# A change to a kernel

A Trainium2 kernel in raw Bass. Each change is traced through the code before it is run; then its result is given, and at the end why.

## The inputs

From the reference program:

~~~python
D_MODEL = 1024
BATCH = 1
SEQ = 256
DEPTH = 1
HEAD_DIM = 64
N_DIFF_HEADS = D_MODEL // 2 // (2 * HEAD_DIM)
DIFF_WIDTH = N_DIFF_HEADS * 2 * HEAD_DIM
N_DIL_HEADS = D_MODEL // 2 // HEAD_DIM
DIL_WIDTH = N_DIL_HEADS * HEAD_DIM
MIX_WIDTH = DIFF_WIDTH + DIL_WIDTH
DIL_PATTERNS = ((128, 1), (512, 4), (2048, 16))
N_BUCKETS = 32
REL_MAX_DIST = 1024
Q_BLOCK = 128
N_EXPERTS = 16
EC_K = 2
D_FF = 256 * ((8 * D_MODEL // 3 + 255) // 256)
NORM_EPS = 1e-6
SUBLN_EPS = 1e-5
NEG = -1e30
DEPTH_2 = 2
GRID_W = 64
CTX_LEN = 256
N_MIXERS = 3
ROPE_THETA = 10000.0
LN_EPS = 1e-5
RMS_EPS = 1e-6
D_FF_2 = 4 * D_MODEL
MLA_HEADS = 8
MLA_Q_RANK = 512
MLA_KV_RANK = 256
MLA_NOPE = 128
MLA_ROPE = 64
MLA_V = 128
NA_HEADS = 16
NA_HEAD_DIM = D_MODEL // NA_HEADS
NA_WIN_ROWS = 8
NA_WIN_COLS = 16
GQA_HEAD_DIM = 128
GQA_Q_HEADS = D_MODEL // GQA_HEAD_DIM
GQA_KV_HEADS = GQA_Q_HEADS // 4
GQA_GROUP = GQA_Q_HEADS // GQA_KV_HEADS
_drawn_inputs = setup_inputs
def setup_inputs(seed=0):
    out = dict(first_inputs(seed))
    for name, value in second_inputs(seed + 1).items():
        if name != "x":
            out[name + "_2"] = value
    return out
def setup_inputs(seed=0):
    import zlib
    import numpy as np
    out = dict(_drawn_inputs(seed))
    spreads = {}
    factors = {'lam_q1': 3.134,
     'lam_q2': 8.0,
     'subln_g': 4.225,
     'norm2_g': 3.586,
     'norm_f_g': 2.85,
     'mla_q_norm_2': 8.0,
     'mla_kv_norm_2': 8.0,
     'na_b_qkv_2': 8.0,
     'na_rpb_2': 8.0}
    for name, (base, spread) in spreads.items():
        noise = np.random.default_rng([zlib.crc32(name.encode()), seed]).standard_normal(out[name].shape)
        drawn = base * np.exp(spread * noise) if base else spread * noise
        out[name] = __import__('jax').numpy.asarray(drawn.astype(out[name].dtype))
    for name, factor in factors.items():
        out[name] = (out[name] * factor).astype(out[name].dtype)
    return out
~~~

## The kernel

This version passes the check below. Parts that the changes do not touch are left out, as marked.

~~~python
from contextlib import ExitStack
import numpy as np
import concourse.bass as bass
from concourse import mybir
F32 = mybir.dt.float32
ALU = mybir.AluOpType
ACT = mybir.ActivationFunctionType
AX = mybir.AxisListType
P = 128
D = 1024
KC = D // P
S = 256
# ... lines 13 to 18 left out
CAP = 2 * S // N_EXPERTS
D_FF = 2816
# ... lines 21 to 35 left out
C_ID, C_FLIP, C_MASK, C_ROPE, C_IOTA, C_ALL = 0, 128, 256, 512, 768, 800
# ... lines 37 to 80 left out
def build(nc, A):
    ctx = ExitStack()
    with nc.Block(no_gpsimd_drain=True) as block, ctx:
# ... lines 84 to 87 left out
        ps = ctx.enter_context(nc.psum_tensor("ps", [P, 8, 512], F32))
# ... lines 89 to 99 left out
        e_own = sem("moe_own")
        scp = sb("scp", [KC, 32])
        ident = cst[:, C_ID:C_ID + P]
# ... lines 103 to 245 left out
        class Pass(Run):
# ... lines 247 to 249 left out
            def part(self, i):
# ... lines 251 to 273 left out
            def ev(self, eng, on):
                for i, j in enumerate(self.jobs):
                    if j.on == on:
                        eng.wait_ge(job_done.sem, self.base + (i // self.per + 1) * self.per)
                        j.evac(self.part(i)).then_inc((job_act if on == "act" else job_dve).sem, 1)
# ... lines 279 to 310 left out
        class TurnedProducts:
# ... lines 312 to 378 left out
            def combine(self, dve, g):
# ... lines 380 to 382 left out
                def two(y):
# ... lines 384 to 404 left out
        def to_act(out, scale=1.0, bias=0.0, cols=None):
            return lambda bank: nc.scalar.activation(out, bank if cols is None else bank[:, 0:cols],
                                                     ACT.Identity, bias=bias, scale=scale)
        def to_dve(out, scale=None, bias=None, cols=None):
            def go(bank):
                b = bank if cols is None else bank[:, 0:cols]
                if scale is None and bias is None:
                    return nc.vector.tensor_copy(out, b)
                if bias is None:
                    return nc.vector.tensor_scalar(out, b, scale, None, ALU.mult)
                if scale is None:
                    return nc.vector.tensor_scalar(out, b, bias, None, ALU.add)
                return nc.vector.tensor_scalar(out, b, scale, bias, ALU.mult, ALU.add)
            return go
        def turn(i, out, scale=None, bias=None, cols=None):
            if i % 2 == 0:
                return to_act(out, 1.0 if scale is None else scale, 0.0 if bias is None else bias, cols), "act"
            return to_dve(out, scale, bias, cols), "dve"
        def transposes(n, src, dst, scale=None, bias=None):
            jobs = []
            for c in range(n):
                mms = [((P, t * P, t * P + P), src(t, c), ident, True, True, True, None) for t in range(NT)]
                ev, on = turn(c, dst(c), scale and scale(c), bias and bias(c), S)
# ... lines 428 to 431 left out
        class Attention:
# ... lines 433 to 445 left out
            def pe_units(self, pe):
                def scores(u):
                    if u >= 2:
                        pe.wait_ge(exp_done.sem, self.b["e"] + u - 1)
                    for lo, hi, lhsT, rhs, start, stop in self.units[u]["scores"]:
                        last = nc.tensor.matmul(ps[:, self.bank + u % 2, lo:hi], lhsT, rhs, start=start, stop=stop,
                                                skip_group_check=True)
                    last.then_inc(score_done.sem, 1)
                def turn_over(u):
# ... lines 455 to 458 left out
                    for t in range(nt):
                        for c in range(nk):
                            col = (c * nt + t) * P
                            last = nc.tensor.transpose(ps[:, self.bank + 2, col:col + P],
                                                       self.probs[:, u % 2, (t * nk + c) * P:(t * nk + c + 1) * P], ident)
# ... lines 464 to 491 left out
            def act_units(self, act):
                for u, unit in enumerate(self.units):
# ... lines 494 to 508 left out
            def dve_units(self, dve, own, tally):
# ... lines 510 to 517 left out
                def results(u):
# ... lines 519 to 521 left out
                    for t in range(unit["nt"]):
                        out = unit["out"](t)
                        o = 256 * (u % 2) + t * P
                        part = ps[:, self.bank + 3, o:o + out.shape[1]]
                        if unit.get("minus") is not None:
                            dve.wait_ge(out_done.sem, self.b["o"] + u)
                            last = nc.vector.scalar_tensor_tensor(out, part, inv[:, t:t + 1], out, ALU.mult, ALU.add)
                        else:
                            last = nc.vector.tensor_scalar(out, part, inv[:, t:t + 1], None, ALU.mult)
                    last.then_inc(out_done.sem, 1)
                top(0)
                for u, unit in enumerate(self.units):
# ... lines 534 to 556 left out
        class PairAttention:
# ... lines 558 to 572 left out
            def pe(self, pe, free):
                last_u = len(self.units) - 1
                def scores(u):
                    if u >= 2:
                        pe.wait_ge(self.top, 2 * (u - 1))
                    for b, lo, hi, lhsT, rhs, start, stop in self.units[u]["scores"]:
                        last = nc.tensor.matmul(ps[:, 2 * (u % 2) + b, lo:hi], lhsT, rhs, start=start, stop=stop,
                                                skip_group_check=True)
                    last.then_inc(self.scored, 1)
                def turn_over(u):
                    for b in range(2):
# ... lines 584 to 587 left out
                        for c in range(4):
                            last = nc.tensor.transpose(ps[:, 4 + i % self.TURNS, c * P:c * P + P],
                                                       self.probs[:, u % self.PROBS, b, c * P:c * P + P], ident)
                        last.then_inc(self.turned, 1)
                def times_values(j):
# ... lines 593 to 595 left out
                    for out, lhsT, rhs, start, stop in self.pairs[j]["values"](ps[:, 7, 256 * (j % 2):256 * (j % 2) + S],
                                                                               self.probsT[j % 2]):
                        last = nc.tensor.matmul(out, lhsT, rhs, start=start, stop=stop, skip_group_check=True)
# ... lines 599 to 611 left out
            def copy(self, act, u, b):
                i = 2 * u + b
                act.wait_ge(self.turned, i + 1)
                j, t = divmod(u, self.per)
# ... lines 616 to 619 left out
                return nc.scalar.activation(dst, src, ACT.Identity)
            def act(self, act):
                for u in range(len(self.units) + 1):
                    if u < len(self.units):
                        for b in range(2):
# ... lines 625 to 628 left out
                            nc.scalar.activation(probs, probs, ACT.Exp, bias=self.column(0, u, b), scale=-1.0,
# ... lines 630 to 655 left out
        class HeadPairs:
# ... lines 657 to 670 left out
            def pe(self, pe):
                n = len(self.units)
                def scores(u):
                    if u >= 2:
                        pe.wait_ge(self.exped, 2 * (u - 1))
                    for b, lo, hi, lhsT, rhs, start, stop in self.units[u]:
                        last = nc.tensor.matmul(ps[:, 2 * (u % 2) + b, lo:hi], lhsT, rhs, start=start, stop=stop,
                                                skip_group_check=True)
                    last.then_inc(self.scored, 1)
                def turn_over(u):
                    for b in range(2):
# ... lines 682 to 685 left out
                        for c in range(4):
                            last = nc.tensor.transpose(ps[:, 4 + i % self.TURNS, c * P:c * P + P],
                                                       self.probs[:, u % self.PROBS, b, c * P:c * P + P], ident)
                        last.then_inc(self.turned, 1)
                def times_values(j):
# ... lines 691 to 693 left out
                    for b in range(2):
                        for c in range(4):
                            last = nc.tensor.matmul(ps[:, 6 + j % 2, S * b:S * b + S], self.values(2 * j + b, c),
                                                    self.probsT[j % 2][:, b, c, :], start=(c == 0), stop=(c == 3),
                                                    skip_group_check=True)
# ... lines 699 to 708 left out
            def act(self, act):
                for u in range(len(self.units) + 1):
# ... lines 711 to 720 left out
                    if u >= 1:
                        j, t = divmod(u - 1, NT)
                        for b in range(2):
# ... lines 724 to 727 left out
                            nc.scalar.activation(self.probsT[j % 2][:, b, :, t * P:t * P + P],
                                                 ps[:, 4 + i % self.TURNS, :].rearrange("p (c q) -> p c q", c=4),
                                                 ACT.Identity).then_inc(self.copied, 1)
# ... lines 731 to 752 left out
        class FirstAttention:
# ... lines 754 to 767 left out
            def pe(self, pe):
                def scores(u):
# ... lines 770 to 772 left out
                    for t in range(NT):
                        for b in range(2):
                            rows = slice(HD * b, HD * b + HD)
                            last = nc.tensor.matmul(ps[:, b, t * S:t * S + S], qkT[rows, q, t * P:(t + 1) * P], qkT[rows, k, :],
                                                    start=True, stop=True, skip_group_check=True)
                    last.then_inc(self.scored, 1)
                def turn_over(u):
                    for b, i in enumerate(self.turns[u]):
# ... lines 781 to 783 left out
                        for c in range(2):
                            for t in range(NT):
                                at = t * S + c * P
                                last = nc.tensor.transpose(ps[:, 2 + i % 2, (c * NT + t) * P:(c * NT + t) * P + P],
                                                           self.probs[u % 3][:, b, at:at + P], ident)
                        last.then_inc(self.turned, 1)
                def times_values(u):
# ... lines 791 to 793 left out
                    for out, lhsT, rhs, start, stop in self.units[u]["values"](ps[:, 4 + u % 2, 0:S], self.probsT[u % 2]):
                        last = nc.tensor.matmul(out, lhsT, rhs, start=start, stop=stop, skip_group_check=True)
# ... lines 796 to 810 left out
            def act(self, act, between):
                n = len(self.units)
                for u in range(n + 1):
                    if u < n:
                        for b in range(2):
                            for t in range(NT):
# ... lines 817 to 820 left out
                                nc.scalar.activation(probs, probs, ACT.Exp, bias=self.columns(0, u, 2 * b + t, 1), scale=-1.0,
                                                     accum_out=self.columns(1, u, 2 * b + t, 1)).then_inc(self.exped, 1)
                    if u >= 1:
                        for b, i in enumerate(self.turns[u - 1]):
# ... lines 825 to 827 left out
                            nc.scalar.activation(self.probsT[(u - 1) % 2][:, b, :, :].rearrange("p c q -> p (c q)"),
                                                 ps[:, 2 + i % 2, :], ACT.Identity).then_inc(self.copied, 1)
                    between(act, u)
            def dve(self, dve):
                n = len(self.units)
                for u in range(n + 1):
# ... lines 834 to 852 left out
                    for b in range(2):
                        for t in range(NT):
                            part = self.probs[u % 3][:, b, t * S:t * S + S]
                            inv = self.columns(2, u, 2 * b + t, 1)
                            if b and unit["lam"] is not None:
                                whole = self.probs[u % 3][:, 0, t * S:t * S + S]
                                dve.wait_ge(self.scaled, 4 * u + t + 1)
                                last = nc.vector.scalar_tensor_tensor(whole, part, inv, whole, ALU.mult, ALU.add)
                            else:
                                last = nc.vector.tensor_scalar(part, part, inv, None, ALU.mult)
# ... lines 863 to 877 left out
        def rms_act(act, acts, dves, srcs, junk, at):
            for i, src in enumerate(srcs):
# ... lines 880 to 947 left out
        def plan_ada(layer, lo, hi):
            for i in range(lo, hi):
                half, k = divmod(i, KC)
# ... lines 951 to 963 left out
        def ada_jobs(layer, half, rows):
            jobs = []
            for b in range(2):
                chunk = 24 * half + 12 * b
                mms = [((P, P * c, P * c + P), rows[:, b, P * c:P * c + P], ident, True, True, True, None) for c in range(3)]
# ... lines 969 to 993 left out
        for lo, hi in ((3, 6), (6, 8), (0, 3)):
# ... lines 995 to 1033 left out
        cjobs = [Job([((P, 0, P), vrow[:, 0, :], ident, True, True, True, None)], to_dve(vcol[:, 0:P], cols=P), "dve"),
                 Job([((P, 0, V_ALL - P), vrow[0:V_ALL - P, 1, :], ident[0:V_ALL - P, 0:V_ALL - P], True, True, True, None)],
# ... lines 1036 to 1041 left out
        run_h = Run(transposes(KC, lambda t, c: h[:, t, c * P:(c + 1) * P], lambda c: hT[:, c, :],
                               scale=lambda c: vc(V_N1 + c)))
# ... lines 1044 to 1053 left out
        def value_jobs():
            jobs = []
            for n, lo in enumerate((1024, 2560)):
# ... lines 1057 to 1090 left out
        def _(sp):
# ... lines 1092 to 1099 left out
            src = bass.AP(tensor=table_dram.tensor, offset=table_dram.offset, ap=[[0, P], [1, 12 * 512]])
            sp.dma_start(table_rows, src).then_inc(t1, 16)
            sp.wait_ge(t1, 32)
            src = bass.AP(tensor=table_rows.tensor, offset=table_rows.offset + P - 1, ap=[[12 * 512 - 1, P], [512, 12], [1, WIN]])
# ... lines 1104 to 1106 left out
        def _(act):
# ... lines 1108 to 1130 left out
            nc.scalar.activation(h[:, 1, :], x[:, 1, :], ACT.Identity, scale=small[:, 1:2]).then_inc(a1.sem, a1("h1"))
            run_h.ev(act, "act")
            load_rows(rows[5:], later_loaded)
            for i, name in enumerate(("lam_q1", "lam_k1", "lam_q2", "lam_k2")):
# ... lines 1135 to 1137 left out
            nc.scalar.activation(small[:, 44:60], vcol[:, V_C:V_C + 16], ACT.Exp, scale=-1.0)\
# ... lines 1139 to 1201 left out
        def row_out(row, bank, eng):
            src = ps[:, bank, 0:ADA_W]
            return nc.scalar.activation(row, src, ACT.Identity) if eng == "act" else nc.vector.tensor_copy(row, src)
# ... lines 1205 to 1221 left out
        @block.sync
        def _(sp):
            feed(sp)
        @block.scalar
        def _(act):
            att1.act(act, between)
        @block.vector
        def _(dve):
            dve.wait_ge(win_loaded, 16)
            att1.dve(dve)
        early.close()
        gate_d = A["w_gate"].rearrange("l e k f -> (l e k) f")
        up_d = A["w_up"].rearrange("l e k f -> (l e k) f")
        down_d = A["w_down"].rearrange("l e k f -> (l e k) f")
# ... lines 1236 to 1243 stand in the diff
            return rows[:, c:c + n, :], n * D
        def mla_sources():
            dq = A["mla_w_dq_2"].rearrange("l (k p) f -> p (l k) f", p=P)
            uq = A["mla_w_uq_2"].rearrange("l (k p) f -> p (l k) f", p=P)
            return {"dq": [(dq[:, 4 * i:4 * i + 4, :], 4 * Q_RANK) for i in range(2)],
                    "dkv": [(A["mla_w_dkv_2"].rearrange("l (k p) f -> p (l k) f", p=P), KC * (KV_RANK + ROPE))],
                    "uq": [(uq[:, 2 * i:2 * i + 2, :], 2 * MLA_HEADS * (NOPE + ROPE)) for i in range(2)],
                    "ukv": [(A["mla_w_ukv_2"][0, k * P:(k + 1) * P, :], 2 * D) for k in range(2)]}
        def plan_mla(ids, *names):
            for name in names:
                if name == "o":
                    ids["o"] = plan_square(A["mla_w_o_2"].rearrange("l (k p) f -> p (l k) f", p=P))
                elif name in ("o0", "o1", "o2"):
                    lo = 3 * int(name[1])
# ... lines 1258 to 1264 left out
        def ctx_mlp_piece(w, m, q):
            if w == 1:
                rows = A["mlp_w1_2"][0, 2 * P * q:2 * P * (q + 1), bass.ds(m * D, D)]
                return rows.rearrange("(k p) f -> p k f", p=P), 2 * D
            return mlp_piece(0, 2, m * 4 + q)
        def mlp_piece(layer, w, g):
            if w == 1:
                return A["mlp_w1_2"][layer].rearrange("(k p) f -> p k f", p=P)[:, :, bass.ds(g * (2 * P), 2 * P)], KC * 2 * P
            return A["mlp_w2_2"][layer, bass.ds(g * (2 * P), 2 * P), :].rearrange("(k p) f -> p k f", p=P), 2 * D
# ... lines 1274 to 1281 left out
        def plan_expert(e):
            for i in range(PIECES):
# ... lines 1284 to 1296 left out
        for d in range(2):
            for i in range(PIECES):
# ... lines 1299 to 1332 left out
        def load_gate(eng, n, gate):
            eng.wait_ge(gate_stored, 32 if n < 2 else 64)
            eng.dma_start(gate[:, :], gate_rows[n:n + 1, :].partition_broadcast(P).rearrange("q o d -> q (o d)"))\
# ... lines 1336 to 1338 left out
        xe = sb("xe", [KC, CAP], keep)
# ... lines 1340 to 1351 left out
        ahead = sb("first_expert", [EARLY, D_FF], mid)
# ... lines 1353 to 1357 left out
        xe_ready, e_add = sem("xe_ready"), sem("moe_added")
        run_ada = Run(ada_jobs(0, 0, rows0[:, 0:2, :]) + ada_jobs(0, 1, rows0[:, 2:4, :]), (0, 1, 6, 7))
        run_m = Run(transposes(DIFF_HEADS, lambda t, c: mix[:, t, c * P:(c + 1) * P], lambda c: hT[:, c, :],
                               scale=lambda c: scol[:, c:c + 1]), (0, 1))
        def out_jobs():
            jobs = []
            for t in range(NT):
                for half in range(2):
                    mms = [((P, 0, 512), hT[:, k, t * P:(t + 1) * P], sq_at(id_out, k, 512 * half, 512 * half + 512),
                            k == 4, k == 3, False, id_out[k][0]) for k in (4, 5, 6, 7, 0, 1, 2, 3)]
                    part = x[:, t, 512 * half:512 * half + 512]
                    jobs.append(Job(mms, lambda bank, part=part: nc.vector.tensor_tensor(part, bank, part, ALU.add),
                                    "dve", [id_out[k][0] for k in (0, 3, 6)] if (t, half) == (1, 1) else ()))
            return jobs
        def turned_jobs():
            jobs = []
            for t in range(NT):
                for b in range(2):
                    mms = [((P, c * P, c * P + P), h[:, t, (4 * b + c) * P:(4 * b + c + 1) * P], ident, True, True, True, None)
                           for c in range(4)]
                    dst = hT[:, 4 * b:4 * b + 4, t * P:(t + 1) * P]
                    def ev(bank, b=b, dst=dst):
                        src = bank.rearrange("p (c s) -> p c s", c=4)
                        return nc.vector.tensor_copy(dst, src) if b else nc.scalar.activation(dst, src, ACT.Identity)
# ... lines 1382 to 1394 left out
        run_at = Run([Job([((16, t * P, t * P + P), aff[:, t, :], ident, True, True, True, None) for t in range(NT)],
                          lambda bank: nc.vector.tensor_copy(affT[0:16, :], bank[0:16, 0:S]), "dve")], (6,))
        run_st = Run([Job([((P, t * 16, t * 16 + 16), affT[0:16, t * P:(t + 1) * P], ident[0:16, 0:16], True, True, True, None)
# ... lines 1398 to 1403 left out
        def gathered(bank):
            gain = vcol[:, V_N2:V_N2 + KC].rearrange("p (c o) -> p c o", o=1).to_broadcast([P, KC, CAP])
            return nc.vector.tensor_tensor(xe[:, :, :], bank[:, 0:KC * CAP].rearrange("p (c s) -> p c s", c=KC), gain, ALU.mult)
        def first_gathered(bank):
            gain = vcol[:, V_N2:V_N2 + KC].rearrange("p (q b o) -> p q b o", b=2, o=1).to_broadcast([P, 4, 2, CAP])
            return nc.vector.tensor_tensor(xe[:, :, :].rearrange("p (q b) s -> p q b s", b=2),
# ... lines 1410 to 1414 left out
        run_g = Run([Job([((P, b * P, b * P + P), picked[:, b * P:b * P + P], ident, True, True, True, None) for b in range(2)],
# ... lines 1416 to 1467 left out
        def _(act):
# ... lines 1469 to 1503 left out
            nc.scalar.activation(picked[:, :], ps[:, 4, 0:2 * P], ACT.Identity).then_inc(a2.sem, a2("picked"))
            run_g.ev(act, "act")
        @block.vector
        def _(dve):
# ... lines 1508 to 1525 left out
            for i in (1, 4):
                part = modc[:, 0, 8 * i:8 * i + 8, :]
                link(dve, nc.vector.tensor_scalar(part, part, 1.0, None, ALU.add))
# ... lines 1529 to 1578 left out
            nc.vector.memset(small[:, 61:62], 0.0).then_inc(e_add, 2)
# ... lines 1580 to 1582 left out
        def one_plus(dve, i):
            part = modc[:, 1, 8 * i:8 * i + 8, :]
            link(dve, nc.vector.tensor_scalar(part, part, 1.0, None, ALU.add))
        ln_loaded = Count(sem("ln_loaded"))
        streams = (x, cx)
        def modulated(layer, which, s, dst, off=0):
            y = streams[s]
            return transposes(KC, lambda t, c: y[:, t, c * P:(c + 1) * P], lambda c: dst[:, c, off:off + S],
                              scale=lambda c: mod(layer, which + 1, c, s), bias=lambda c: mod(layer, which, c, s))
        def gate_jobs(layer, which, s, gB, on=None):
            jobs = []
            for half in range(2):
                mms = [((P, c * P, c * P + P), mod(layer, which, 4 * half + c, s).to_broadcast([P, P]), ident,
# ... lines 1596 to 1599 left out
        def row_jobs(col, dst):
            jobs = []
            for half in range(2):
                mms = [((P, c * P, c * P + P), vc(col + 4 * half + c).to_broadcast([P, P]), ident, True, True, False, None)
# ... lines 1604 to 1607 left out
        def load_ln(act, which, layer, lnb):
            for i, g in enumerate("gb"):
# ... lines 1610 to 1612 left out
        def gated(bank, part, gate):
            link(nc.vector, nc.vector.tensor_tensor(bank, bank, gate, ALU.mult))
            return nc.vector.scalar_tensor_tensor(part, part, ALPHA, bank, ALU.mult, ALU.add)
        def square_jobs(oT, where, s, gB):
            jobs = []
            for t in range(NT):
                for half in range(2):
                    mms = [((P, 0, 512), oT[:, k, t * P:(t + 1) * P], sq_at(where, k, 512 * half, 512 * half + 512),
                            k == 0, k == KC - 1, False, where[k][0]) for k in range(KC)]
                    part = streams[s][:, t, 512 * half:512 * half + 512]
                    gate = gB[:, 512 * half:512 * half + 512]
                    jobs.append(Job(mms, lambda bank, part=part, gate=gate: gated(bank, part, gate), "dve",
                                    sorted({n for n, _ in where.values()}) if (t, half) == (1, 1) else ()))
            return jobs
        class LatentAttention:
            def __init__(self, s, ids, buf, banks):
# ... lines 1629 to 1649 left out
                queries_turned = transposes(4, lambda t, c: cq[:, t, c * P:(c + 1) * P], lambda c: cqT[:, c, :],
                                            scale=lambda c: vc(V_QN + c))
                latents_turned = transposes(2, lambda t, c: ckv[:, t, c * P:(c + 1) * P], lambda c: ckvT[:, c, :],
                                            scale=lambda c: vc(V_KVN + c)) \
# ... lines 1654 to 1658 left out
                def spread(i, out, scale=None, cols=None):
                    if s:
                        return turn(i, out, scale, None, cols)
                    return to_act(out, 1.0 if scale is None else scale, 0.0, cols), "act"
# ... lines 1663 to 1702 left out
                if s == 0:
                    units = []
                    for j in range(MLA_HEADS // 2):
                        for t in range(NT):
                            sc = []
                            for b in range(2):
                                for n, keys in enumerate((kTc, kT)):
                                    sc.append((b, n * S, n * S + S, qT[:, 2 * j + b, t * P:(t + 1) * P], keys[:, 2 * j + b, :],
                                               n == 0, False))
                            for n, rot in enumerate((kpeTc, kpeT)):
# ... lines 1713 to 1736 left out
            def rope(self, dve, y, groups, table, t, scratch):
# ... lines 1738 to 1745 left out
                for i, (z, n) in enumerate(((x1, 0), (x2, 1), (x1, 1), (x2, 0))):
# ... lines 1747 to 1819 left out
            def tokens_dve(self, dve):
                cq, ckv, kpe, a, v = self.buf["cq"], self.buf["ckv"], self.buf["kpe"], self.a, self.v
                def invert(i, width, squares, var, root):
                    dve.wait_ge(a.sem, a.at(squares))
                    part = small[:, i:i + 2]
                    nc.vector.tensor_scalar(part, part, 1.0 / width, 1e-6, ALU.mult, ALU.add).then_inc(v.sem, v(var))
                    dve.wait_ge(a.sem, a.at(root))
                    link(dve, nc.vector.reciprocal(part, part))
# ... lines 1828 to 1878 left out
        eg = hg = hgT = ye
# ... lines 1880 to 1918 left out
        for t in range(NT):
            for half in range(2):
                mms = [((P, 0, 512), buf["hT"][:, k, t * P:(t + 1) * P], ctx_w("nv", k, 512 * half, 512), k == 0, k == KC - 1,
                        False, ids_c[f"nv{k // 2}"]) for k in range(KC)]
                def ev(bank, t=t, half=half):
                    part = slice(512 * half, 512 * half + 512)
                    return nc.vector.tensor_tensor(cx[:, t, part], bank, vbc[:, part], ALU.add)
                jobs.append(Job(mms, ev, "dve"))
        run_nv = Pass(jobs, CB, 1, nv_used)
        ca = Steps(sem("ctx_act"), ["ln_sd", "ln_sd2"])
        cv = Steps(sem("ctx_dve"), ["ln_var", "ln_done", "ln_var2", "ln_done2"])
        moe_used = sem("moe_piece_used")
        UNITS = [(2, i) for i in (3, 6, 9, 12, 15)] + [(3, i) for i in (2, 5, 8)]
        gs_ready = sem("gs_ready")
        own_ready, weighed_ready, gathered_out = \
            sem("own_ready"), sem("weighed_ready"), sem("moe_gathered")
        e_tr2 = sem("moe_tr2")
        e_exp, e_h, e_tr, e_trA, e_trV = (sem(f"moe_{n}") for n in ("exp", "h", "tr", "trA", "trV"))
        e_yA, e_yV, e_sc = sem("moe_yA"), sem("moe_yV"), sem("moe_scattered")
        c_used, c_relu, c_square, c_added = \
            sem("ctx_mlp_used"), sem("ctx_relu"), sem("ctx_square"), sem("ctx_mlp_added")
        GATE, REST, UP = 0, 1, 2
# ... lines 1941 to 1949 stand in the diff
                                     start=(k == 0), stop=(k == KC - 1))
                for j in range(4):
                    two = w[:, :, 16 + 2 * min(j, 2):18 + 2 * min(j, 2)]
                    last = nc.tensor.matmul(ps[32 * j:32 * j + 32, REST, 256 * up:256 * up + 256], xe[:, k, :], two,
                                            start=(k == 0 and not up), stop=(k == KC - 1), skip_group_check=True)
                last.then_inc(moe_used, 1)
                used(i)
                between(i)
            pe.wait_ge(e_h, e * 2 + 1)
            for i in range(4):
                last = nc.tensor.transpose(ps[:, 3, P * i:P * i + P], hg[:, i:512:4], ident)
            last.then_inc(e_tr, 1)
            pe.wait_ge(e_trA, e + 1)
            for i in range(2 * KC, PIECES):
                w = piece(i)
                if i == 2 * KC + 3:
                    pe.wait_ge(e_h, e * 2 + 2)
                    for n in range(2):
                        last = nc.tensor.transpose(ps[:, REST, P * n:P * n + P], hg[:, 512 + n:768:2], ident)
                    last.then_inc(e_tr2, 1)
                elif i == 2 * KC + 5:
                    pe.wait_ge(e_trV, e + 1)
                c0 = 3 * (i - 2 * KC)
                for half in range(2):
                    for c in range(c0, min(c0 + 3, FCH)):
                        j = c % 4
                        if c < 16:
                            at = P * (c % 4) + 32 * (c // 4)
                        else:
                            at = P * (4 + c % 2) + 32 * ((c - 16) // 2)
                        last = nc.tensor.matmul(ps[32 * j:32 * j + 32, GATE if half else UP, :], hgT[:, at:at + 32],
                                                w[:, (c - c0) * D + 512 * half:(c - c0) * D + 512 * half + 512],
                                                start=(c < 4), stop=(c >= FCH - 4))
                last.then_inc(moe_used, 1)
                used(i)
                between(i)
                if i == 2 * KC + 1:
                    pe.wait_ge(weighed_ready, e + 1)
                    for (_, lo, hi), lhsT, rhs, start, stop, _, _ in gather_mms(lambda t: chosen[:, t, :], 0):
                        nc.tensor.matmul(ps[:, 3, lo:hi], lhsT, rhs, start=start, stop=stop)
                    for t in range(NT):
                        last = nc.tensor.transpose(ps[:, 3, S + t * P:S + t * P + P],
                                                   weighed[:, t, :, :].rearrange("p j s -> p (j s)"), ident)
                    last.then_inc(gathered_out, 1)
            pe.wait_ge(gs_ready, e + 1)
            pe.wait_ge(xe_ready, e + 2)
            pe.wait_ge(e_yA, e + 1)
            pe.wait_ge(e_yV, e + 1)
            for t in range(NT):
                for half in range(2):
                    last = nc.tensor.matmul(ps[:, 2 * t + half, :], gs[:, t * P:(t + 1) * P],
# ... lines 2001 to 2007 stand in the diff
            nc.scalar.activation(hgT[:, 0:512], ps[:, 3, :], ACT.Identity, scale=0.5).then_inc(e_trA, 1)
            if beside:
                beside(act)
# ... lines 2011 to 2023 stand in the diff
            gathered(ps[:, 3, :]).then_inc(xe_ready, 1)
            nc.vector.tensor_copy(gs[:, :], ps[:, 3, S:2 * S]).then_inc(gs_ready, 1)
            if beside:
                beside(dve)
            dve.wait_ge(moe_used, e * PIECES + PIECES)
            nc.vector.tensor_copy(ye[:, 512:1024], ps[:, GATE, :]).then_inc(e_yV, 1)
            for t in range(NT):
                dve.wait_ge(e_sc, e * 2 + (t + 2))
                nc.vector.tensor_tensor(x[:, t, :], ps[:, 2 * t:2 * t + 2, :].rearrange("p b f -> p (b f)"),
                                        x[:, t, :], ALU.add).then_inc(e_add, 1)
        @block.tensor
        def _(pe):
            def attention_front(pe):
                lat.run_q.finished(pe)
# ... lines 2038 to 2096 left out
            def straight(e):
# ... lines 2098 to 2103 left out
                def used(i):
                    if (e, i) in moe_ids:
                        released[moe_ids[e, i]] = (moe_used, e * PIECES + i + 1)
# ... lines 2107 to 2109 left out
            with pe.Fori(0, PAIRS) as m:
                for d in range(2):
                    def piece(i):
                        return slot(pairs.arrived(pe, m, pair_at[d, i]), SLOT)
                    def used(i):
                        pairs.uses(pair_at[d, i], moe_used, (LEAD + d) * PIECES + i + 1, 2 * PIECES)
                    def mlp_part(i):
# ... lines 2117 to 2121 left out
                        if d == 0:
                            if q == 0:
                                pe.wait_ge(c_added, m + 1)
                            for k in range(2):
                                for fc in range(KC):
                                    last = nc.tensor.matmul(ps[:, CB[fc // 2], S * (fc % 2):S * (fc % 2) + S],
                                                            w[:, k, fc * P:(fc + 1) * P], buf["hT"][:, 2 * q + k, :],
                                                            start=(q == 0 and k == 0 and fc % 2 == 0),
                                                            stop=(q == 3 and k == 1), skip_group_check=True)
                        else:
                            if q == 0:
                                pe.wait_ge(c_square, m * 4 + 4)
                            for t in range(NT):
                                for half in range(2):
                                    for fc in range(2):
                                        last = nc.tensor.matmul(ps[:, CB[2 * t + half], :],
# ... lines 2138 to 2140 left out
                                                                skip_group_check=True)
# ... lines 2142 to 2153 left out
        def _(pool):
# ... lines 2155 to 2157 left out
            with pool.Fori(0, N_EXPERTS) as e:
                pool.wait_ge(gathered_out, e + 1)
                nc.gpsimd.tensor_copy(chosen[:, :, :], sel[:, :, bass.ds(e + 1, 1), :].rearrange("p t o s -> p t (o s)"))
                nc.gpsimd.tensor_copy(own[:, :, 0:CAP], sel[:, :, bass.ds(e, 1), :].rearrange("p t o s -> p t (o s)"))
                nc.gpsimd.tensor_copy(own[:, :, CAP:CAP + 1], aff[:, :, bass.ds(e, 1)]).then_inc(own_ready, 1)
                pool.wait_ge(own_ready, e + 1)
                for t in range(NT):
                    mine = own[:, t, 0:CAP].rearrange("p (o s) -> p o s", o=1).to_broadcast([P, 4, CAP])
                    gate = own[:, t, CAP:CAP + 1].rearrange("p (o s) -> p o s", o=1).to_broadcast([P, 4, CAP])
                    last = nc.gpsimd.tensor_tensor(weighed[:, t, :, :], mine, gate, ALU.mult)
                last.then_inc(weighed_ready, 1)
        @block.scalar
        def _(act):
            nc.scalar.activation(small[:, 63:64], zeros[:, 0:1], ACT.Identity).then_inc(e_sc, 1)
# ... lines 2172 to 2279 left out
        def _(act):
            nc.scalar.activation(small[:, 60:61], zeros[:, 0:1], ACT.Sqrt)
            act.wait_ge(e_add, 2 * N_EXPERTS + 1)
            nc.scalar.activation(gB[:, :], x[:, 0, :], ACT.Square, accum_out=inv_f[:, 0:1]).then_inc(af.sem, af("sq0"))
            act.wait_ge(e_add, 2 * N_EXPERTS + 2)
# ... lines 2285 to 2292 left out
        def _(dve):
            link(dve, nc.vector.tensor_tensor(fold[:, 0, :], vcol[:, V_NF:V_NF + 8],
                                              modc[:, 0, 8:16, 0:1].rearrange("p c o -> p (c o)"), ALU.mult))
            dve.wait_ge(e_add, 2 * N_EXPERTS + 2)
# ... lines 2297 to 2302 left out
            for t in range(NT):
                last = nc.vector.tensor_scalar(diag[:, t, :], ident, inv_f[:, t:t + 1], None, ALU.mult)
# ... lines 2305 to 2354 left out
        def mlp(name, layer, s, ids, banks_free, input_normed, prefetch=None, beside=None, tail=None, finish=None, mixed=None):
# ... lines 2356 to 2412 left out
            def _(pe):
# ... lines 2414 to 2420 left out
                def first(g):
# ... lines 2422 to 2430 left out
                    for n in (0, 1, 6, 4, 3, 5, 2) if g == 0 else range(7):
# ... lines 2432 to 2449 left out
                        for k in range(4):
                            last = nc.tensor.matmul(ps[:, bank + b, at * P:at * P + P], lhs[:, k, :], rhs[:, k, :],
                                                    start=(k == 0), stop=(k == 3), skip_group_check=True)
                    last.then_inc(first_done.sem, 1)
                    released[ids[1, g]] = (first_done.sem, fb + g + 1)
                def product(n, g):
# ... lines 2456 to 2460 left out
                    return nc.tensor.matmul(ps[:, BANK[n], :], lhs, rhs, start=(g == 0), stop=(g == FAST - 1),
                                            skip_group_check=True)
                def plain(g, t, half):
                    w2 = slot(ids[2, g], 2 * D).rearrange("p (k f) -> p k f", k=2)
                    for fc in range(2):
                        last = nc.tensor.matmul(ps[:, LATE_BANK[t, half], :], h1(g)[:, fc, t * P:(t + 1) * P],
                                                w2[:, fc, 512 * half:512 * half + 512], start=(g == FAST and fc == 0),
                                                stop=(g == GROUPS - 1 and fc == 1), skip_group_check=True)
# ... lines 2469 to 2511 left out
            def _(act):
# ... lines 2513 to 2520 left out
                nc.scalar.activation(tokens[:, 0, :, :].rearrange("p k f -> p (k f)"), ps[:, BANK[1], :], ACT.Identity)\
# ... lines 2522 to 2525 left out
            def _(dve):
# ... lines 2527 to 2555 left out
                def combine(g):
                    bank = 2 * (g % 4)
                    b0, b1 = ps[:, bank, :], ps[:, bank + 1, :]
                    def two(y):
# ... lines 2560 to 2564 left out
                    link(dve, nc.vector.tensor_tensor(parts[:, 0:7:6, :], two(b0[:, P:3 * P]), both(parts[:, 7, :]), ALU.add))
                    link(dve, nc.vector.tensor_tensor(parts[:, 5, :], parts[:, 6, :], b0[:, 3 * P:4 * P], ALU.add))
                    link(dve, nc.vector.tensor_tensor(parts[:, 3:5, :], parts[:, 5:7, :], both(b1[:, 0:P]), ALU.add))
                    nc.vector.tensor_tensor(parts[:, 1:3, :], parts[:, 4:6, :], two(b1[:, P:3 * P]), ALU.add)\
# ... lines 2569 to 2573 left out
                def join():
                    def flat(i):
                        return tokens[:, i, :, :].rearrange("p k f -> p (k f)")
                    C = view(hT, 4, 512)
                    one, u2, u3 = flat(0), flat(1), flat(2)
                    dve.wait_ge(first_product_out.sem, yb + 1)
                    for i, (out, left, n, op) in enumerate(((C[:, 0, :], one, 2, ALU.add), (u2, one, 6, ALU.add),
# ... lines 2581 to 2586 left out
                    for t in range(NT):
                        for half in range(2):
                            part, gate = C[:, 2 * t + half, :], gB[:, 512 * half:512 * half + 512]
                            y = x[:, t, 512 * half:512 * half + 512]
                            link(dve, nc.vector.tensor_tensor(part, part, gate, ALU.mult))
                            last = nc.vector.scalar_tensor_tensor(y, y, ALPHA, part, ALU.mult, ALU.add)
# ... lines 2593 to 2642 left out
        for i, (k, n) in enumerate((("cq", NT), ("cqT", 4), ("qpe", NT))):
# ... lines 2644 to 2654 left out
        def _(sp):
            feed(sp)
            rpb = A["na_rpb_2"]
            src = bass.AP(tensor=rpb.tensor, offset=rpb.offset, ap=[[0, GRID_W], [1, NA_HEADS * RPB_N]])
# ... lines 2659 to 2695 left out
        def load_window(act):
            act.wait_ge(rpb_stored, 16)
            for half in range(2):
                src = bass.AP(tensor=rpb_rows.tensor, offset=rpb_rows.offset + 4 * RPB_W + 15 + RPB_W * (1 - half),
# ... lines 2700 to 2704 left out
        class BiasTables:
            def __init__(self):
                self.cleared, self.ready = sem("na_zeros"), sem("na_tables")
            def pool(self, pool):
# ... lines 2709 to 2714 left out
                for head in range(NA_HEADS):
# ... lines 2716 to 2718 left out
                    win = bass.AP(tensor=win.tensor, offset=win.offset, ap=[list(win.ap[0]), [RPB_W, 6], [1, GRID_W]])
# ... lines 2720 to 2743 left out
        def qk_out(g, f, part):
            n = 2 * (g % 4) + f
            if g < 4:
                dst = qT[:, n, :].rearrange("p (i s) -> p i s", i=2)
                return nc.scalar.activation(dst, part, ACT.Identity, bias=bq[:, n:n + 1], scale=HD ** -0.5)
            dst = kT[:, n, S:2 * S].rearrange("p (i s) -> p i s", i=2)
            return nc.scalar.activation(dst, part, ACT.Identity, bias=vc(V_BQKV + KC + n), scale=1.0)
# ... lines 2751 to 2804 left out
        for j in range(KC):
            for t in range(NT):
                def table(b, j=j, t=t):
                    zero = ring[:, j, 2 * D:2 * D + S]
                    step = S + TABLE * b + 2 * GRID_W * (1 - t)
                    return bass.AP(tensor=zero.tensor, offset=zero.offset, ap=[list(zero.ap[0]), [step, 2], [1, S]])
# ... lines 2811 to 2895 left out
~~~

## The check

Each version is built for the chip and then run in the instruction-level simulator with its race detector on. The run must end, and the outputs must be finite and agree with the reference within bounds. A version can fail by a data race, a semaphore race, a deadlock, NaN or inf, wrong values, a read of memory that it has not written, or a refusal by the build. The simulator fills memory that was never written with NaN and refuses most reads of bytes that still belong to an earlier tile.

## Change 1, to the kernel above

~~~diff
--- before.py
+++ after.py
@@ -1236,8 +1236,8 @@
         PIECES = 24
         def moe_piece(e, i):
             if i < 2 * KC:
-                src = (gate_d, up_d)[i % 2]
-                return src[bass.ds(e * D + (i // 2) * P, P), :], D_FF
+                src = (gate_d, up_d)[i // KC]
+                return src[bass.ds(e * D + (i % KC) * P, P), :], D_FF
             c = 3 * (i - 2 * KC)
             n = min(3, FCH - c)
             rows = down_d[bass.ds(e * D_FF, D_FF), :].rearrange("(p c) f -> p c f", p=P)
@@ -1941,9 +1941,9 @@
         def expert_pe(pe, e, piece, used, between):
             pe.wait_ge(xe_ready, e + 1)
             for i in range(2 * KC):
-                k, up = divmod(i, 2)
-                if i < 2:
-                    pe.wait_ge(e_add, e * 2 + (i + 1))
+                up, k = divmod(i, KC)
+                if k == 0:
+                    pe.wait_ge(e_add, e * 2 + (up + 1))
                 w = piece(i)[:, 0:D_FF].rearrange("p (f c) -> p f c", c=FCH)
                 for j in range(4):
                     nc.tensor.matmul(ps[32 * j:32 * j + 32, UP if up else GATE, :], xe[:, k, :], w[:, :, 4 * j:4 * j + 4],
@@ -2001,7 +2001,7 @@
                                             ye[:, 512 * half:512 * half + 512], start=True, stop=True)
                 last.then_inc(e_sc, 1)
         def expert_act(act, e, beside=None):
-            act.wait_ge(moe_used, e * PIECES + 2 * KC)
+            act.wait_ge(moe_used, e * PIECES + KC)
             nc.scalar.activation(eg[:, 0:512], ps[:, 0, :], ACT.Tanh, scale=0.5).then_inc(e_exp, 1)
             nc.scalar.activation(eg[:, 512:768], ps[:, REST, 0:256], ACT.Tanh, scale=0.5).then_inc(e_exp, 1)
             act.wait_ge(e_tr, e + 1)
@@ -2011,13 +2011,13 @@
             act.wait_ge(moe_used, e * PIECES + PIECES)
             nc.scalar.activation(ye[:, 0:512], ps[:, UP, :], ACT.Identity).then_inc(e_yA, 1)
         def expert_dve(dve, e, beside=None):
-            for n, (lo, hi, gate, up) in enumerate(((0, 512, ps[:, GATE, :], ps[:, UP, :]),
-                                                    (512, 768, ps[:, REST, 0:256], ps[:, REST, 256:512]))):
-                part = eg[:, lo:hi]
+            for n, (lo, hi, gate) in enumerate(((0, 512, ps[:, GATE, :]), (512, 768, ps[:, REST, 0:256]))):
                 dve.wait_ge(e_exp, e * 2 + (n + 1))
-                nc.vector.scalar_tensor_tensor(part, part, 1.0, gate, ALU.add, ALU.mult).then_inc(e_own, 1)
+                nc.vector.scalar_tensor_tensor(eg[:, lo:hi], eg[:, lo:hi], 1.0, gate, ALU.add, ALU.mult).then_inc(e_own, 1)
+            dve.wait_ge(moe_used, e * PIECES + 2 * KC)
+            for n, (lo, hi, up) in enumerate(((0, 512, ps[:, UP, :]), (512, 768, ps[:, REST, 256:512]))):
                 dve.wait_ge(e_own, e * 2 + (n + 1))
-                nc.vector.tensor_tensor(part, up, part, ALU.mult).then_inc(e_h, 1)
+                nc.vector.tensor_tensor(eg[:, lo:hi], up, eg[:, lo:hi], ALU.mult).then_inc(e_h, 1)
             dve.wait_ge(e_tr2, e + 1)
             nc.vector.tensor_scalar(hgT[:, 512:768], ps[:, REST, 0:256], 0.5, None, ALU.mult).then_inc(e_trV, 1)
             dve.wait_ge(gathered_out, e + 2)
~~~

### Trace

1. Hunks in order.
 - `moe_piece`: the source of weight pieces 0..15 changes from gate/up alternating to eight gate pieces, then eight up pieces.
 - `expert_pe`: `up, k = divmod(i, KC)`. The `e_add` wait moves to i = 0 and i = 8. Banks GATE 0, REST 1, UP 2; operands `xe`, `w`.
 - `expert_act`: the `moe_used` wait before the two Tanh drops from e*24+16 to e*24+8. They read banks 0 and 1 and write `eg`.
 - `expert_dve`: one loop becomes two, with a new wait `moe_used >= e*24+16` between them. Banks 0, 1, 2; `eg`; semaphores `e_exp`, `e_own`, `e_h`.

2. Do the pieces and the products agree? `src = (gate_d, up_d)[i // KC]` with rows `e*D + (i % KC)*P`: i = 0 is gate rows 0..127 of the expert, i = 7 is gate rows 896..1023, i = 8 is up rows 0..127, i = 15 is up rows 896..1023. In the product, `divmod(0, 8)` = (0, 0), `divmod(7, 8)` = (0, 7), `divmod(8, 8)` = (1, 0), `divmod(15, 8)` = (1, 7). So `xe[:, k, :]` meets the rows of chunk k, and the bank choice `UP if up else GATE` meets the right matrix. Shapes remain [128, 2816]. How the left-out planning lines and the `ahead` buffer fill the first pieces is not printed. Nothing printed disagrees.

3. Do the accumulation flags survive the new order? For REST, `start=(k == 0 and not up)`. At i = 0 each of the four j writes its own quadrant 32j..32j+31, columns 0:256, with start. The Trainium skill's PSUM page says such a matmul clears the bits of the whole 2 KiB bank in the written quadrant, so columns 256:512 also have clear bits. Pieces 1..7 add into 0:256. At i = 8 the write goes to 256:512 without start and finds clear bits, so it overwrites; 9..15 add. Gate bits are not cleared again in these pieces, since no later start in them falls on REST. GATE starts at i = 0 and UP at i = 8, each in its own bank. The sums are right.

4. Is the `e_add` wait late enough for the reused banks? The adds of `expert_dve` read `ps[:, 2*t:2*t+2, :]`: t = 0 reads banks 0 and 1, t = 1 reads banks 2 and 3. i = 0 waits e*2+1 and writes banks 0 and 1; i = 8 waits e*2+2 and writes bank 2 and REST. For e = 0, the memset's increment by 2 meets both waits. For e = 1 the waits are 3 and 4, after the first and second adds. Bank 3 is first written after i = 15, so it is also covered.

5. Can the counts deadlock? `last.then_inc(moe_used, 1)` gives 8 after the gate pieces of expert 0 and 16 after the up pieces. Tanh needs 8, DVE's second loop needs 16, and PE reaches 16 with no wait on `e_exp`, `e_own` or `e_h` in the printed lines. PE then waits `e_h >= 1`, which DVE gives. For e = 1 the numbers are 32 and 40. `e_exp`, `e_own` and `e_h` still each rise by 2 per expert. The `beside` calls keep their later place, so the waits in `mlp_part` see the same sequence. No cycle appears.

6. Is `eg` safe? Tanh of expert e writes `eg` after `moe_used` e*24+8. The previous transposes of `hg` (the same buffer, `eg = hg = ...`) precede those increments: the skill's TensorE page states that matmuls complete in program order. DVE's first loop waits `e_exp`, increments `e_own`, and the second loop waits `e_own` e*2+1 and e*2+2 before reading `eg`. A same-engine read after write is therefore covered by a semaphore.

7. Who touches REST at the same time? Previously Tanh waited for 16, that is, after every REST write of both gate and up. Now at count 8 ACT runs
 `nc.scalar.activation(eg[:, 512:768], ps[:, REST, 0:256], ACT.Tanh, ...)`
 while PE goes on to i = 8..15 with
 `nc.tensor.matmul(ps[32 * j:32 * j + 32, REST, 256 * up:256 * up + 256], ...)`, columns 256:512 of the same bank 1, all four quadrants. DVE's first loop, n = 1, also reads `ps[:, REST, 0:256]` after `e_exp` 2 and without waiting for 16.
 The bytes differ: 0:256 against 256:512. The bank and the quadrants are the same.

8. Does any line order these? On the PE side, between i = 7 and i = 15 the printed waits are `e_add >= e*2+2` (given by DVE in the expert before) and the arrival of pieces inside `piece(i)`. Neither depends on this expert's `e_exp` or `e_own`. On the ACT side only `moe_used >= e*24+8` stands, and PE increments it at i = 7, before the first up write. DVE waits only `e_exp`. The wait for 16 comes after the read of REST. Left-out `between` bodies could hold further waits, but the printed ones concern `c_added` and `c_square` of the context MLP, not this read.

9. Do disjoint columns excuse it? The skill's PSUM page states that a TensorE write and a ScalarE or VectorE access to one bank × quadrant at once raise a collision even at disjoint columns, and that a colliding reader mostly gets wrong data. Its rule is to guard by bank × quadrant, not by address. GATE is clean: bank 0 receives no write during the up phase. UP is clean: DVE reads it after 16. Only REST is exposed, by both ACT and DVE. The kernel elsewhere places halves of 256 columns in one bank (for instance bank 7 in `PairAttention`), but the waits there are left out, so nothing follows from that about the checker.

10. Later users of REST: transposes into `ps[:, REST, ...]` at i = 19 wait `e_h >= e*2+2`, after DVE's last REST read. That closes.

11. Weighing: the index maps, flags, counts and `eg` all hold. The remaining fault is the unordered bank 1 access: PE's up pieces write columns 256:512 while Tanh and the first DVE loop read columns 0:256, from expert 0 onward on every schedule. The forecast is a bank conflict reported by the race check. The remaining doubt is whether the detector judges by bank or by bytes; by bytes alone this version would pass.

Verdict before the run: it fails with a data race (chance of passing: 25 in 100).

### Result

The version failed with a data race.

~~~text
PsumBankConflict: PSUM bank conflict (core 0): PE WRITE(ps) and the earlier Activation READ(ps) both use PSUM bank 1, partitions 0-31, and nothing orders them: the earlier instruction is Activation instruction #116 and engine PE is only synchronized with Activation instructions through #112.
Prior Instruction I-5679 : ACT Activation out=[dt.float32@expert_work_set+512:[[1024, 128], [1, 256]]] in=[dt.float32@ps_set+512:[[4096, 128], [1, 256]], 0, 0.5, 0] func=ActivationFunctionType.Tanh  update:S[moe_exp]++1
Current Instruction I-1650 :  PE Matmult out=[dt.float32@ps_set+768:[[4096, 32], [1, 256]]] in=[dt.float32@ring_set+21520:[[24576, 128], [22, 128], [1, 2]], dt.float32@xe_set+160:[[256, 128], [1, 32]]] start_tensor_calc=False stop_tensor_calc=False tile_size=(128, 32) tile_position=(0, 0) 
~~~

## Trying a fix

Steps 7 to 9 found it: PE's write at `ps_set+768` is the first up product into REST, bank 1, and Activation #116 is the second Tanh, reading `ps_set+512`. PE knows Activation only through #112. The up phase needs a wait covering Tanh and DVE reads.

~~~diff
--- before.py
+++ after.py
@@ -1949,4 +1949,6 @@
                     nc.tensor.matmul(ps[32 * j:32 * j + 32, UP if up else GATE, :], xe[:, k, :], w[:, :, 4 * j:4 * j + 4],
                                      start=(k == 0), stop=(k == KC - 1))
+                if up and k == 0:
+                    pe.wait_ge(e_own, e * 2 + 2)
                 for j in range(4):
                     two = w[:, :, 16 + 2 * min(j, 2):18 + 2 * min(j, 2)]
~~~

The second `e_own` increment follows DVE's REST read, itself behind Tanh's `e_exp`, so both reads precede every up write there. Tanh and the first DVE loop need only count 8, already given, so no cycle appears. The four UP products of piece 8 stay ahead of the wait. `e_own` rises by two per expert on DVE alone. The remaining risk is a left-out line, such as the filling of `ahead`, that assumes the old piece order. Chance of passing: 87 in 100.

The patched version deadlocked.

~~~text
DeadlockException: Deadlock detected!
simulate(): machine quiescent with 30 timeline(s) still parked — deadlock:
  core 0 I-11960: parked on SemWait { wait: SyncWait { sync_type: semaphore, id: 179, ant_name: Some("moe_gathered"), wait_mode: sem_ge_reg, wait_value: None, wait_reg: Some("Pool_tmp_5645") }, receive_overhead_ns: 8 }
  core 0 I-1567: parked on DeviceAcquire { device: Engine { engine: PE, component: WAIT_STAGE }, role: OTHER, parts: DeviceParts { mask: 65535, mode: 0 } }
  core 0 I-1567: parked on SemWait { wait: SyncWait { sync_type: semaphore, id: 100, ant_name: Some("moe_own"), wait_mode: sem_ge_imm, wait_value: Some(2), wait_reg: None }, receive_overhead_ns: 29 }
  core 0 I-1568: parked on DeviceAcquire { device: Engine { engine: PE, component: WAIT_STAGE }, role: OTHER, parts: DeviceParts { mask: 65535, mode: 0 } }
[cut]
~~~

### A second try, on top of the first

The first try fixed the right conflict in a place that could not work. PE, at I-1567, is parked on `moe_own` >= 2 for expert 0. The first message's `xe_set+160` is 5 * 32, so k = 5 and i = 13, not the first up product as that cause said. The up products before it drew no report, so Activation had likely synchronized with PE after them, through left-out work that `between` issues. The new wait at i = 8 blocks that work, so the Tanh that leads to `e_own` is never reached. The line for `moe_gathered` is a consequence; the rest of the list is cut. A repair must order the readers after PE's writes instead: Tanh of GATE stays at 8, and Tanh of REST waits for 16. DVE's REST read follows through `e_exp`. Only the REST half of the lowered wait was the fault.

~~~diff
--- before.py
+++ after.py
@@ -1949,6 +1949,4 @@
                     nc.tensor.matmul(ps[32 * j:32 * j + 32, UP if up else GATE, :], xe[:, k, :], w[:, :, 4 * j:4 * j + 4],
                                      start=(k == 0), stop=(k == KC - 1))
-                if up and k == 0:
-                    pe.wait_ge(e_own, e * 2 + 2)
                 for j in range(4):
                     two = w[:, :, 16 + 2 * min(j, 2):18 + 2 * min(j, 2)]
@@ -2006,4 +2004,5 @@
             act.wait_ge(moe_used, e * PIECES + KC)
             nc.scalar.activation(eg[:, 0:512], ps[:, 0, :], ACT.Tanh, scale=0.5).then_inc(e_exp, 1)
+            act.wait_ge(moe_used, e * PIECES + 2 * KC)
             nc.scalar.activation(eg[:, 512:768], ps[:, REST, 0:256], ACT.Tanh, scale=0.5).then_inc(e_exp, 1)
             act.wait_ge(e_tr, e + 1)
~~~

PE again reaches i = 15 without needing `e_exp`, `e_own` or `e_h`, as in the passing kernel, so the cycle is gone. All REST writes come before count e*24+16, and both readers now follow it; the next REST write waits for `e_h` e*2+2. GATE keeps its early Tanh and early DVE product, and no up product writes bank 0. What remains is a left-out line tied to the old piece order, such as the filling of `ahead`. Chance of passing: 88 in 100.

The patched version passed the check.

The pass confirms that the reads of REST now follow the up products, which cures the fault; the patch was not run on a chip. It gives up the early Tanh and first DVE product on REST. That left-out `between` work blocked the first try remains a guess. "A repair must order the readers" is too narrow: another bank would do. "All REST writes" omits later `hg` transposes and `ye` products.

## Why change 1 failed

The rule is the Trainium skill's PSUM page's, and the checker agrees: two engines' accesses to one bank and quadrant need an order even at disjoint columns. Before the change, ACT's wait for 2 * KC pieces gave it, and `e_exp` passed it to DVE. The page says that colliding reads mostly get wrong data, so on a chip the Tanh could read wrong values whenever the two overlap.

The deadlock of the first try has its own rule: an engine may be held for a reader only if that reader can get there without the work being held. ACT or DVE likely needs PE work from after that wait before it can finish expert 0's first loop; the lines are left out. The first try's "need only count 8" counted the printed waits alone, and the deadlock shows that its "no cycle appears" was false.

The trace in hindsight. Steps 7 to 9 decided it: the REST columns, the missing order, and the bank × quadrant rule.

Step 8 is false for expert 0: `e_add >= e*2+2` "(given by DVE in the expert before)". There the wait is for 2, and DVE's memset with `then_inc(e_add, 2)` gives it, as step 4 says. Its "On the ACT side only `moe_used >= e*24+8` stands" also reads too little: the first try's deadlock indicates that, in expert 0, ACT or DVE depends on later PE work, likely in left-out lines. Some early up products may therefore precede the Tanh in order, but not the one reported. The finding stands.

Step 10 calls the read before `e_h` DVE's last of REST, which is not so: DVE reads `ps[:, REST, 0:256]` again after `e_tr2`. That read is ordered too, since PE's next printed write to bank 1, in the matmuls with `ye`, waits `e_yV`, which DVE gives later.

Step 2 left the planning lines unseen; the patched version keeps the new piece order and passed with right values. The first result settles step 11's doubt: for two engines' accesses to PSUM, this checker goes by bank and partitions, not by bytes. The conflict of DVE's first loop stays unconfirmed, since the message names only ACT and the patched version orders both reads.

To carry over. When a wait is lowered so that one half of a PSUM bank is read before the other half is finished, check for another engine still writing that bank in the same partitions; disjoint columns do not separate them. Before holding the writer instead, check that the reader needs none of the work being held.
